# A change to a kernel

A Trainium2 kernel in raw Bass. Each change is traced through the code before it is run; then its result is given, and at the end why.

## The inputs

From the reference program:

~~~python
D_MODEL = 1024
BATCH = 1
SEQ = 256
DEPTH = 4
GRID_W = 64
CTX_LEN = 256
N_MIXERS = 3
N_RWKV = (DEPTH + 2) // 3
N_SSD = (DEPTH + 1) // 3
N_ATTN = DEPTH // 3
NORM_EPS = 1e-6
RW_HEAD = 64
RW_HEADS = D_MODEL // RW_HEAD
RW_DECAY_LORA = 64
RW_A_LORA = 64
RW_GATE_LORA = 128
RW_GN_EPS = 64e-5
SSD_INNER = 2 * D_MODEL
SSD_HEAD = 64
SSD_HEADS = SSD_INNER // SSD_HEAD
SSD_GROUPS = 8
SSD_STATE = 128
SSD_CONV = 3
SSD_CHUNK = 64
SSD_CONV_DIM = SSD_INNER + 2 * SSD_GROUPS * SSD_STATE
SSD_IN_DIM = SSD_INNER + SSD_CONV_DIM + 2 * SSD_HEADS
AT_HEADS = 16
AT_KV_HEADS = 4
AT_HEAD = 64
AT_WINDOW = 128
AT_BLOCK = 128
ROPE_BASE = 10000.0
FFN_DIM = 2816
FFN_CONV = 3
kernel_name = 'hybrid_rwkv_ssd_swa_flow_backbone'
~~~

The reference program's inputs, by name, type and shape:

~~~text
x: float32 [1, 256, 1024]
c: float32 [1, 1024]
ctx: float32 [1, 256, 1024]
c_ctx: float32 [1024]
ada_w: float32 [4, 1024, 6144]
ada_b: float32 [4, 6144]
norm1_g: float32 [4, 1024]
norm2_g: float32 [4, 1024]
ffn_w_in: float32 [4, 1024, 5632]
ffn_conv: float32 [4, 3, 5632]
ffn_w_out: float32 [4, 2816, 1024]
final_g: float32 [1024]
rw_mu: float32 [2, 6, 1024]
rw_wr: float32 [2, 1024, 1024]
rw_wk: float32 [2, 1024, 1024]
rw_wv: float32 [2, 1024, 1024]
rw_wo: float32 [2, 1024, 1024]
rw_w0: float32 [2, 2, 1024]
rw_w1: float32 [2, 2, 1024, 64]
rw_w2: float32 [2, 2, 64, 1024]
rw_a0: float32 [2, 2, 1024]
rw_a1: float32 [2, 2, 1024, 64]
rw_a2: float32 [2, 2, 64, 1024]
rw_g1: float32 [2, 1024, 128]
rw_g2: float32 [2, 128, 1024]
rw_kk: float32 [2, 1024]
rw_ka: float32 [2, 1024]
rw_rk: float32 [2, 16, 64]
rw_ln_g: float32 [2, 1024]
rw_ln_b: float32 [2, 1024]
ssd_w_in: float32 [1, 1024, 6208]
ssd_conv_w: float32 [1, 3, 4096]
ssd_conv_b: float32 [1, 4096]
ssd_dt_bias: float32 [1, 2, 32]
ssd_a_log: float32 [1, 2, 32]
ssd_d: float32 [1, 32]
ssd_norm_g: float32 [1, 2048]
ssd_w_out: float32 [1, 2048, 1024]
at_w_qkv: float32 [1, 1024, 1536]
at_w_o: float32 [1, 1024, 1024]
at_sink: float32 [1, 16]
~~~

## The kernel

This version passes the check below. Parts that the changes do not touch are left out, as marked.

~~~python
from contextlib import ExitStack, contextmanager
import math
import concourse.bass as bass
from concourse import mybir
P = 128
D = 1024
KD = D // P
CTX = 256
SEQ = 256
T = CTX + SEQ
SEG = 256
NCH = T // P
# ... lines 13 to 23 left out
Q = 64
# ... lines 25 to 27 left out
BLK = 16
# ... lines 29 to 39 left out
CONST = ["ident", "mean", "blk", "cent", "blkmean", "ones", "gi0", "gi1", "mean256", "si0", "si1"]
# ... lines 41 to 43 left out
class Counts:
# ... lines 45 to 47 left out
    def mark(self, sem, label, n=1):
        name = getname(sem)
        self.now[name] = self.now.get(name, 0) + n
        assert label is None or label not in self.marks, label
        if label is not None:
            self.marks[label] = (name, self.now[name], self.loop_name)
        return n
    def at(self, label, i=None, back=0):
        if self.draft is None:
            return 1
        name, value, loop = self.draft.marks[label]
        if loop is None:
            return value
        step, trips = self.draft.loops[loop][name]
        if i is None:
            return value + (trips - 1) * step
        value -= back * step
        assert value >= 1, (label, value)
        return i * step + value
    def here(self, sem, i=None):
        name = getname(sem)
# ... lines 69 to 75 left out
    def end(self, sem, stage):
        self.ends[(getname(sem), stage)] = self.now.get(getname(sem), 0)
    def ended(self, sem, stage):
        return 1 if self.draft is None else self.draft.ends.get((getname(sem), stage), 0)
# ... lines 80 to 86 left out
    def loop(self, eng, name, trips, start=0):
        before = dict(self.now)
# ... lines 89 to 92 left out
        for sem, v in list(self.now.items()):
            step = v - before.get(sem, 0)
            if step:
                self.loops.setdefault(name, {})[sem] = (step, trips)
                self.now[sem] = before.get(sem, 0) + trips * step
def getname(sem):
    return sem if isinstance(sem, str) else sem.name
def program(nc, a, out, draft, scratch, blocks_dram, layers=range(DEPTH), mixers=True, only=range(DEPTH)):
    C = Counts(draft)
    ctx = ExitStack()
    with ctx:
        def sb(name, *shape):
            return ctx.enter_context(nc.sbuf_tensor(name, [P, *shape], F32))
        def sem(name):
            return ctx.enter_context(nc.semaphore(name))
        PS = ctx.enter_context(nc.psum_tensor("PS", [P, 8, 512], F32))
# ... lines 109 to 111 left out
        WR = sb("WR", 2, 8, P)
        BIG = sb("BIG", 20480)
        WORK = sb("WORK", WORK_N)
# ... lines 115 to 117 left out
        MS = sb("MS", 2 * DEPTH + 1, KD, 2)
# ... lines 119 to 126 left out
        def const(name, n=1):
            c = CONST.index(name)
            return K[:, c * P:(c + n) * P]
# ... lines 130 to 132 left out
        pe_done = sem("pe_done")
        w_used = sem("w_used")
        act_done = sem("act_done")
        vec_done = sem("vec_done")
        pool_done = sem("pool_done")
        w_loaded = [sem(f"w_loaded{n}") for n in range(4)]
        w2_loaded = [sem(f"w2_loaded{n}") for n in range(4)]
        w2_used = sem("w2_used")
        ada_loaded = [sem(f"ada_loaded{s}") for s in range(4)]
        cond_loaded = sem("cond_loaded")
        half_loaded = [sem("half_loaded0"), sem("half_loaded1")]
        in_loaded = sem("in_loaded")
        vec_loaded = sem("vec_loaded")
        side_loaded = [sem(f"side_loaded{s}") for s in range(4)]
        stored = sem("stored")
        scratch_stored = sem("scratch_stored")
        gram_stored = sem("gram_stored")
        blocks_loaded = sem("blocks_loaded")
        inverse_stored = sem("inverse_stored")
        inverse_loaded = sem("inverse_loaded")
        loads_started = sem("loads_started")
        PROGRESS = (pe_done, w_used, act_done, vec_done, pool_done)
        pe, act, vec, pool, sp = nc.tensor, nc.scalar, nc.vector, nc.gpsimd, nc.sync
        def enter(eng, own, stage):
            for s in PROGRESS:
                if s not in own and C.ended(s, stage) > 0:
                    eng.wait_ge(s, C.ended(s, stage))
        def leave(own, stage):
            for s in own:
                C.end(s, stage)
        def v(ins, label=None, i=None):
            ins.then_inc(vec_done, C.mark(vec_done, label))
            vec.wait_ge(vec_done, C.here(vec_done, i))
        def lag(ins, label=None):
# ... lines 167 to 170 left out
        def s(ins, label=None, i=None):
            ins.then_inc(act_done, C.mark(act_done, label))
            if i is not None:
                act.wait_ge(act_done, C.here(act_done, i))
            elif C.draft is not None and C.here(act_done) > LEAD:
                act.wait_ge(act_done, C.here(act_done) - 1)
        def g(ins, label=None, i=None):
            ins.then_inc(pool_done, C.mark(pool_done, label))
            pool.wait_ge(pool_done, C.here(pool_done, i))
        def act_last():
            act.wait_ge(act_done, C.here(act_done))
# ... lines 182 to 184 left out
        def load_unit(i, label, *parts):
            slot = C.now.get("unit", 0) // 2 % 2
            slot_of[label] = slot
            for h in range(2):
# ... lines 189 to 191 left out
                for n, (dst, src) in enumerate(parts):
                    ks = slice(4 * h, min(4 * h + 4, src.shape[1]))
# ... lines 194 to 200 left out
        def use_unit(i, label, outs, rhs, nk, first, last, m=P, ready=None):
# ... lines 202 to 212 left out
        def two_units(labels, outs, rhs, ready):
# ... lines 214 to 217 left out
            for k in range(KD):
                pe.wait_ge(*ready(k))
                for n, label in enumerate(labels):
# ... lines 221 to 227 left out
        ST = BIG[:, 0:17 * P].rearrange("p (b c) -> p b c", c=P)
        XIN = WORK[:, 4096:8192].rearrange("p (c d) -> p c d", d=D)
        flat1 = lambda ap: ap.rearrange("(r c) -> r c", c=P)
        flat2 = lambda ap: ap.rearrange("a (r c) -> (a r) c", c=P)
        blocks = []
        for l in range(DEPTH):
            blocks.append([flat1(a["ada_b"][l]), flat1(a["norm1_g"][l]), flat1(a["norm2_g"][l])]
                          + ([flat1(a["final_g"])] if l == 0 else []))
            conv = flat2(a["ffn_conv"][l])
            blocks += [[conv[0:66]], [conv[66:132]]]
        for j in range(2):
            blocks.append([flat2(a["rw_mu"][j]), flat2(a["rw_w0"][j]), flat2(a["rw_a0"][j]), flat1(a["rw_kk"][j]),
                           flat1(a["rw_ka"][j]), flat1(a["rw_rk"][j].rearrange("h n -> (h n)")),
                           flat1(a["rw_ln_g"][j]), flat1(a["rw_ln_b"][j])])
        blocks.append([flat2(a["ssd_conv_w"][0]), flat1(a["ssd_conv_b"][0])])
        blocks.append([flat1(a["ssd_norm_g"][0])])
        B_RW, B_SSD, B_SSDN = 12, 14, 15
        CONDITION = ST[0:16, 16, :]
        nrows = [sum(x.shape[0] for x in b) for b in blocks]
        first_column = [sum(nrows[:b]) for b in range(len(blocks) + 1)]
        assert first_column[-1] <= 1200
        def columns(b, c0, n):
            return PV[:, bass.ds(c0 + first_column[b], n)]
        ADA = BIG[:, 4096:20480].rearrange("p (q k c) -> p q k c", q=4, k=KD)
        AW = WORK[:, 4096:8192]
        ACC = WORK[:, 8192:10240].rearrange("p (b s c) -> p b s c", b=2, s=2)
        ROWS = WORK[:, 10240:12288].rearrange("p (q c) -> p q c", q=4)
# ... lines 255 to 261 stand in the diff
                cond_loaded, C.mark(cond_loaded, None, 16))
            for n, name in enumerate(("c_ctx", "c")):
                src = a["c"][0] if n else a["c_ctx"]
                sp.dma_start(CONDITION[8 * n:8 * n + 8, :], flat1(src)).then_inc(
                    cond_loaded, C.mark(cond_loaded, "condition" if n else None, 16))
            w = rows(a["ada_w"][0])
            def load(q):
                sp.dma_start(ADA[:, q], w[:, :, q * 512:q * 512 + 512]).then_inc(
                    ada_loaded[q], C.mark(ada_loaded[q], f"ada.load{q}", 16))
            load(0)
            sp.dma_start(XIN[:, 0:2, :], a["ctx"][0].rearrange("(c p) d -> p c d", p=P)).then_inc(
# ... lines 273 to 288 stand in the diff
                w_used, C.mark(w_used, None, 4))
            def by_input(q):
                if q == 0:
                    pe.wait_ge(act_done, C.at("silu_c"))
                pe.wait_ge(ada_loaded[q], C.at(f"ada.load{q}"))
                for k in range(BY_VEC, KD):
                    pe.matmul(PS[0:2, q, :], SC[:, k, :], ADA[:, q, k, :], start=k == BY_VEC, stop=False)
            def by_sum(q):
                pe.wait_ge(vec_done, C.at(f"ada.acc{q}"))
                for n in range(2):
                    mm = pe.matmul(PS[0:2, q, :], E2[:, n:n + 2], ACC[:, q % 2, n, :], start=False, stop=n == 1)
                mm.then_inc(pe_done, C.mark(pe_done, f"ada.r{q}", LEAD if q == 0 else 1))
            def to_columns(q):
                pe.wait_ge(act_done, C.at(f"ada.row{q}"))
                for m in range(4):
                    mm = pe.transpose(PS[:, 4 if q < 3 else 1, 32 + 8 * q + 2 * m:34 + 8 * q + 2 * m], ROWS[0:2, q, m * P:m * P + P],
                                      const("ident")[0:2, 0:2])
                mm.then_inc(pe_done, C.mark(pe_done, f"ada.{q}"))
            def transposed(k):
                if k >= 3:
                    pe.wait_ge(act_done, C.at(f"x{k - 3}"))
                for c in range(NCH):
                    mm = pe.transpose(PS[:, 5 + k % 3, c * P:(c + 1) * P], XIN[:, c, k * P:(k + 1) * P], const("ident"))
                mm.then_inc(pe_done, C.mark(pe_done, f"xt{k}"))
            def params(n):
                pe.wait_ge(act_done, C.at(f"x{KD - 1}" if n < 3 else "par3"))
                for j in range(4):
                    b = PARAM_ORDER[4 * n + j]
                    mm = pe.transpose(PS[:, 5 + n % 3, j * P:j * P + nrows[b]], ST[0:nrows[b], b, :],
                                      const("ident")[0:nrows[b], 0:nrows[b]])
                mm.then_inc(pe_done, C.mark(pe_done, f"pt{n}"))
# ... lines 320 to 346 stand in the diff
            act.activation(SC[:, :, 0], PS[:, 4, 0:8], ACT.Silu).then_inc(act_done, C.mark(act_done, None, LEAD))
            s(act.activation(SC[:, :, 1], PS[:, 4, 8:16], ACT.Silu), "silu_c")
# ... lines 349 to 371 stand in the diff
                    by = SC[:, k, s:s + 1]
                    if k == 0:
                        v(vec.tensor_scalar(acc[:, s], src(k), by, None, ALU.mult), None, i)
                    else:
                        v(vec.scalar_tensor_tensor(acc[:, s], src(k), by, acc[:, s], ALU.mult, ALU.add),
                          label if (s, k) == (1, n - 1) else None, i)
        def start_vec():
            vec.memset(MC[:, :], 0.0).then_inc(vec_done, C.mark(vec_done, None, LEAD))
            vec.wait_ge(vec_done, LEAD)
            for n, value in enumerate((EPS, GN_EPS, MID, -MID, KK_EPS)):
                v(vec.memset(MC[:, n:n + 1], value))
            v(vec.memset(E2[:, :], 1.0))
            v(vec.memset(E2[:, 1:2], 0.0))
            v(vec.memset(MS[:, :, :, :], 0.0))
            vec.wait_ge(act_done, C.at("silu_c"))
            def sums(q):
                vec.wait_ge(ada_loaded[q], C.at(f"ada.load{q}"))
                if q >= 2:
                    vec.wait_ge(pe_done, C.at(f"ada.r{q - 2}"))
                over_inputs(ACC[:, q % 2], lambda k: ADA[:, q, k, :], f"ada.acc{q}", None, BY_VEC)
            sums(0)
# ... lines 393 to 399 stand in the diff
                first_rows(q)
            leave((vec_done,), "ada")
        def first_rows(q):
            vec.wait_ge(pe_done, C.at(f"ada.{q}"))
            mod_rows(0, 4 * q, 4, PS[:, 4 if q < 3 else 1, 32 + 8 * q:40 + 8 * q], None, None)
        def first_gain():
            first_rows(3)
            norm_gain(0, 0, "ada.gain")
        def mod_rows(l, tile, n, ps, label, i):
# ... lines 409 to 411 left out
        def norm_gain(l, n, label=None):
# ... lines 413 to 415 left out
        def square(dst, x, lo, label=None, i=None):
            v(vec.tensor_tensor(dst[:, lo:T], x, x, ALU.mult), label, i)
        def add_squares(src, lo, label=None, i=None):
            v(vec.tensor_tensor(SS[:, lo:T], SS[:, lo:T], src[:, lo:T], ALU.add), label, i)
# ... lines 420 to 433 left out
        def ride_pool(at, j):
            l, n = RIDES[at][j]
            for h in range(2):
# ... lines 437 to 439 left out
                pool.dma_start(AW[:, 2048 * h:2048 * h + 2048].rearrange("p (k c) -> p k c", k=4),
                               rows(a["ada_w"][l])[:, 4 * h:4 * h + 4, n * 512:n * 512 + 512]).then_inc(
                    half_loaded[h], C.mark(half_loaded[h], f"{at}.load{h}.{j}", 16))
# ... lines 443 to 446 left out
        def ride_sum(at, j, k0, k1):
            for k in range(k0, k1):
                if k % 4 == 0:
                    vec.wait_ge(half_loaded[k // 4], C.at(f"{at}.load{k // 4}.{j}"))
# ... lines 451 to 493 left out
        def half_mean_square(tag, n):
            o = halves(tag)[n][0]
            pe.wait_ge(vec_done, sums_ready(HALVED[tag], n))
            pe.matmul(PS[:, MS_BANK, o], const("mean"), SS[:, o], start=True, stop=False)
            pe.wait_ge(vec_done, C.at(f"{HALVED[tag]}.sq{n}"))
            label = f"{tag}.ms{n}"
            pe.matmul(PS[:, MS_BANK, o], const("mean"), SQB[:, o], start=False, stop=True).then_inc(
                pe_done, 1 if label in C.marks else C.mark(pe_done, label))
        def side_ended(eng, stage):
            for sem_ in (act_done, pool_done):
                if C.ended(sem_, stage) > 0:
                    eng.wait_ge(sem_, C.ended(sem_, stage))
        def last_halves(tag, units, rhs, r_last):
# ... lines 507 to 510 left out
            for n in range(2):
                o = halves(tag)[n][0]
                for j, (m, r, nk) in enumerate(units):
# ... lines 514 to 539 left out
        def first_halves(tag, units):
# ... lines 541 to 545 left out
            for n in range(2):
                o = halves(tag)[n][0]
                for j, (label, i, out, cols) in enumerate(units):
# ... lines 549 to 562 left out
        def half_norm_act(tag, prev, gain, shift):
            table(act, LOGS)
            act.wait_ge(vec_done, C.ended(vec_done, f"{prev}.front"))
            if C.ended(pool_done, prev) > 0:
                act.wait_ge(pool_done, C.ended(pool_done, prev))
            for n in range(2):
# ... lines 569 to 571 left out
                act_last()
                s(act.activation(RS[:, o], RS[:, o], ACT.Exp, scale=-0.5), f"{tag}.rs{n}")
                for k in BY_ACT:
                    act.wait_ge(vec_done, C.at(f"{tag}.t{k}{n}"))
                    s(act.activation(Hk[:, k, o], TMP[k][:, o], ACT.Identity, scale=MS[:, gain, k, sample:sample + 1],
# ... lines 577 to 586 left out
        def add_half(m, n, ps, l, which, added):
            o, sample = halves(added)[n]
            v(vec.scalar_tensor_tensor(X[:, m, o], ps[:, o], MOD[:, l, which * 8 + m, sample:sample + 1], X[:, m, o],
                                       ALU.mult, ALU.add))
            if m % 2 == 0:
                v(vec.tensor_tensor(XSQ[:, o], X[:, m, o], X[:, m, o], ALU.mult))
                v(vec.tensor_tensor(SS[:, o], SS[:, o], XSQ[:, o], ALU.add), f"{added}.ss{n}")
            else:
                v(vec.tensor_tensor(SQB[:, o], X[:, m, o], X[:, m, o], ALU.mult), f"{added}.sq{n}")
        def sums_ready(added, n):
            return C.at(f"{added}.ss{n}" if added in ("mo0", "mo2", "mo3") else f"{added}.sq{n}")
        def norm_pe(tag, prev, lo):
# ... lines 599 to 605 stand in the diff
                pe.wait_ge(vec_done, C.at(f"{added}.ss"))
                pe.matmul(PS[:, 0, lo:T], const("mean"), SS[:, lo:T], start=True, stop=False)
                pe.wait_ge(vec_done, C.at(f"{added}.sq"))
                mm = pe.matmul(PS[:, 0, lo:T], const("mean"), SQB[:, lo:T], start=False, stop=True)
            mm.then_inc(pe_done, C.mark(pe_done, f"{tag}.ms"))
            leave((pe_done, w_used), tag)
        def inverse_root(tag, lo):
            act.wait_ge(pe_done, C.at(f"{tag}.ms"))
            s(act.activation(RS[:, lo:T], PS[:, 0, lo:T], ACT.Ln, bias=MC[:, 0:1]))
            act_last()
            s(act.activation(RS[:, lo:T], RS[:, lo:T], ACT.Exp, scale=-0.5), f"{tag}.rs")
        def norm_act(tag, prev, lo, gain, shift, mixed=None):
# ... lines 618 to 620 left out
            if prev != "ada":
# ... lines 622 to 624 left out
            if prev == "ada":
                act.wait_ge(vec_done, C.at("ada.gain"))
            for k in range(KD) if mixed is not None else BY_ACT:
                act.wait_ge(vec_done, C.at(f"{tag}.t{k}"))
                for n in range(2):
                    if n == 0 and lo:
                        continue
                    s(act.activation(Hk[:, k, SEGS[n]], TMP[k][:, SEGS[n]], ACT.Identity,
                                     scale=MS[:, gain, k, n:n + 1], bias=shift(k, n)), f"{tag}.h{k}" if n else None)
                if mixed is not None:
                    act_last()
                    s(act.activation(mixed[:, k, :], Hk[:, k, :], ACT.Copy, scale=ONE_MINUS[:, k:k + 1]), f"{tag}.m{k}")
# ... lines 637 to 659 left out
        def mixing_norm_vec(l, prev, mixed):
# ... lines 661 to 667 left out
            for n in range(KD + behind):
# ... lines 669 to 679 left out
                if k >= 0:
                    vec.wait_ge(pool_done, C.at(f"{t}.e{k}"))
# ... lines 682 to 725 left out
        def raw_loaded(l, f, h, part):
            sems, slot = (w2_loaded, h) if in_second(f) else (w_loaded, slot_of[f"f{l}.w{f}{h}"])
            return sems[2 * slot + part], C.at(f"f{l}.w{f}{h}.{part}")
        def pair_used(l, f):
            return w2_used if in_second(f) else w_used
        def ffn_in_sp(l):
            w = rows(a["ffn_w_in"][l])
            def load_second(f):
                if f == 1:
                    for sem_, stage in ((act_done, f"mix{l}"), (pool_done, f"mix{l}"), (vec_done, f"mix{l}.front")):
                        if C.ended(sem_, stage) > 0:
                            sp.wait_ge(sem_, C.ended(sem_, stage))
                for h in range(2):
                    for part in range(2):
                        if f >= 3:
                            sp.wait_ge(w2_used, C.at(f"f{l}.{f - 2}." + ("D" if (h, part) == (1, 1) else "r3")))
                        sp.sem_inc(loads_started, 1)
                        sp.dma_start(W2[:, h, 4 * part:4 * part + 4, :],
                                     w[:, 4 * part:4 * part + 4, f * P + h * F:f * P + h * F + P]).then_inc(
                            w2_loaded[2 * h + part], C.mark(w2_loaded[2 * h + part], f"f{l}.w{f}{h}.{part}", 16))
# ... lines 746 to 814 left out
        def ffn_in_act(l):
# ... lines 816 to 818 left out
            def evict(f, bank, n0):
# ... lines 820 to 824 left out
                s(act.activation(EV[f % 2][:, n0:n0 + n, :], ps[:, 0:n, :], ACT.Copy), lab(f, "e" + bank))
            def centre(f, h):
# ... lines 827 to 834 left out
                s(act.activation(halves_of(CV[:, f % 2, h, :]), src, ACT.Copy, scale=tap(h, f)), lab(f, f"m{h}"))
# ... lines 836 to 852 left out
        def ffn_in_vec(l):
# ... lines 854 to 863 left out
            def sums(f):
                for h in range(2):
                    for part in range(2):
                        vec.wait_ge(*raw_loaded(l, f, h, part))
# ... lines 868 to 871 left out
                a11, a12, a21, a22 = (raw(l, f, h, 4 * part, 4 * part + nk) for h in range(2) for part in range(2))
# ... lines 873 to 936 left out
        def ffn_out_sp(l, w):
            def plain(m, r):
                load_unit(None, f"fo{l}.w{m}{r}", unit(w, 8 * r, FFN_K[r], m * P))
            def blocks(f):
                pair, r = divmod(f - NF, PARTS)
                nk = PART_K[r]
                for h in range(2):
                    if not in_second(f):
                        slot_of[f"f{l}.w{f}{h}"] = C.now.get("unit", 0) // 2 % 2
                    for part in range(2):
                        if in_second(f):
                            before_ = f - 2 if f > NF else NF - 1
                            sp.wait_ge(w2_used, C.at(f"f{l}.{before_}." + ("D" if (h, part) == (1, 1) else "r3")))
                            tile, loaded = W2[:, h], w2_loaded[2 * h + part]
                        else:
# ... lines 952 to 954 left out
                            tile, loaded = WR[:, slot], w_loaded[2 * slot + part]
                        k0 = NF // 2 * part + 4 * r
                        sp.sem_inc(loads_started, 1)
                        sp.dma_start(tile[:, 4 * part:4 * part + nk, :],
                                     w[:, k0:k0 + nk, (pair + 4 * h) * P:(pair + 4 * h + 1) * P]).then_inc(
                            loaded, C.mark(loaded, f"f{l}.w{f}{h}.{part}", 16))
            plain(3, 0)
            plain(3, 1)
            blocks(NF)
            plain(3, 2)
            for f in range(NF + 1, NF + NU_OUT):
                blocks(f)
# ... lines 967 to 982 left out
        def ffn_pe(l, lo):
# ... lines 984 to 992 left out
            for m in range(KD):
                if m >= 3:
                    pe.wait_ge(vec_done, part_done(f"fo{l}", m - 3))
                for r in range(3):
                    if (m, r) == (0, 2):
                        pe.wait_ge(vec_done, C.at(f"f{l}.g1"))
                    part(f"fo{l}", opened, lambda k: G[:, k, lo:T], m, r, FFN_BANKS[m], lo, 0, FFN_K[r], r == 2, FFN_K[r])
            leave((pe_done, w_used), f"ffn{l}")
        def ffn_out_pe(l):
# ... lines 1002 to 1017 left out
            def unit_of(f):
# ... lines 1019 to 1022 left out
                w_raw = lambda h, part: lambda k: raw(l, f, h, 4 * part + k)
# ... lines 1024 to 1044 left out
            for r in range(3):
                if r == 2:
                    pe.wait_ge(vec_done, C.at(lab(NF - 1, "g")))
                part(tag, opened, g, 3, r, 4, 0, 0, FFN_K[r], r == 2, FFN_K[r])
# ... lines 1049 to 1057 left out
            else:
                for r in range(3):
                    part(tag, opened, g, 7, r, 5, 0, 0, FFN_K[r], r == 2, FFN_K[r])
# ... lines 1061 to 1063 left out
        def ffn_out_act(l):
            lab = lambda f, name: f"f{l}.{f}.{name}"
            for pair in range(PAIRS):
                f = NF + PARTS * pair + PARTS - 1
                act.wait_ge(vec_done, C.at(lab(NF - 2 + pair, "cv") if pair < 2 else f"{part_tag(f'fo{l}', 2)}.x0"))
                for bank, n0 in (("A", EP1), ("B", EU2), ("C", EP5), ("D", EP4)):
# ... lines 1070 to 1072 left out
                    s(act.activation(EV[pair % 2][:, n0:n0 + n, :], ps[:, 0:n, :], ACT.Copy), lab(f, "e" + bank))
# ... lines 1074 to 1137 left out
        def ffn_pool(l, prev):
            if l + 1 == DEPTH:
                return
            enter(pool, (pool_done,), prev)
            for j in range(len(RIDES[f"f{l}"])):
                ride_pool(f"f{l}", j)
        def ffn_act(l, lo):
# ... lines 1145 to 1152 left out
            with C.loop(act, f"f{l}", NF // 2) as i:
                for q in range(2):
                    act.wait_ge(vec_done, C.at(f"f{l}.cwj", i))
                    for h in range(2):
# ... lines 1157 to 1159 left out
                        s(act.activation(CV[:, q, h, lo:T], PS[:, 2 * q + h, lo:T], ACT.Copy,
                                         scale=CWj[:, q, h, 1:2]), f"f{l}.c{q}{h}", i)
# ... lines 1162 to 1167 left out
        def taps(dst, src, w0, w2, lo, label=None, i=None):
# ... lines 1169 to 1190 left out
        def ffn_vec(l, lo):
# ... lines 1192 to 1196 left out
            v(vec.memset(SS, 0.0))
# ... lines 1198 to 1218 left out
        def residual(i, q, ps, l, which, lo, tag, m=None, src=None):
# ... lines 1220 to 1225 left out
            if q == 0:
                square(XSQ, X[:, m, lo:T], lo, None, i)
                add_squares(XSQ, lo, f"{tag}.ss", i)
            else:
                square(SQB, X[:, m, lo:T], lo, f"{tag}.sq", i)
        def parts_sp(tag, w, order):
            for m, r in order:
                load_unit(None, f"{tag}.w{m}{r}", unit(rows(w), 8 * r, 8, m * P))
        def part(tag, opened, rhs, m, r, bank, lo, k0, k1, last, nk=KD):
# ... lines 1235 to 1248 left out
        def parts_vec(tag, l, banks, r, lo, formed=None):
            v(vec.memset(SS, 0.0))
# ... lines 1251 to 1275 left out
        def end_pe():
            for h in range(2):
                for k in range(4):
                    pe.wait_ge(*normed("nf")(4 * h + k))
                    for c in range(2):
                        mm = pe.transpose(PS[:, 2 * h + c, k * P:(k + 1) * P],
                                          Hk[:, 4 * h + k, (2 + c) * P:(3 + c) * P], const("ident"))
                        if k == 3:
                            mm.then_inc(pe_done, C.mark(pe_done, f"out{c}{h}"))
        def end_act(prev):
            enter(act, (act_done,), prev)
            for h in range(2):
                for c in range(2):
                    act.wait_ge(pe_done, C.at(f"out{c}{h}"))
                    s(act.activation(OUT[:, c, h * 512:(h + 1) * 512], PS[:, 2 * h + c, :], ACT.Copy), f"o{c}{h}")
# ... lines 1291 to 1297 left out
        VTOK = BIG[:, 10240:11264].rearrange("p (c d) -> p c d", c=NCH)
# ... lines 1299 to 1310 left out
        MX, NM, RSUM, ES, RD = (SM[:, 4 * n:4 * n + 4].rearrange("p (u e) -> p u e", u=2) for n in range(5))
# ... lines 1312 to 1320 left out
        def attn_pool(l):
            enter(pool, (pool_done,), f"mix{l - 1}")
# ... lines 1323 to 1331 left out
        def attn_pe(l, lo):
# ... lines 1333 to 1350 left out
            def values(m):
                pe.wait_ge(act_done, C.at(f"qkv.e{10 + m}"))
                for c in range(NCH):
                    mm = pe.transpose(PS[:, 2 + m, c * P:(c + 1) * P], QKV[:, 10 + m, c * P:(c + 1) * P], const("ident"))
# ... lines 1355 to 1359 left out
            def scores(u):
# ... lines 1361 to 1370 left out
                if b >= 2:
                    kc, cut = CUT[b]
                    for e in range(2):
                        mm = pe.matmul(PS[:, bank + e, kc * P:(kc + 1) * P], const("ident"), cut, start=False, stop=True)
                mm.then_inc(pe_done, C.mark(pe_done, f"at.s{u}"))
            def transposed(u):
                pe.wait_ge(vec_done, C.at(f"at.dg{u}"))
                pe.wait_ge(act_done, C.at(f"at.pc{u - 1}" if u else f"at.ex{u}"))
                for kc in range(KEYS(AUNITS[u][1]) // P):
                    for e in range(2):
                        mm = pe.matmul(PS[:, 4 + e, kc * P:(kc + 1) * P], PX[:, u % 2, e, kc * P:(kc + 1) * P],
                                       DG[:, u % 2, e, :], start=True, stop=True)
                mm.then_inc(pe_done, C.mark(pe_done, f"at.pt{u}"))
# ... lines 1384 to 1395 left out
            def output(m, k0=0, k1=KD):
                part(f"mo{l}", opened, lambda k: AO[:, k, lo:T], m, 0, ATT_BANKS[m], lo, k0, k1, True)
# ... lines 1398 to 1414 left out
            for u, (m, b) in enumerate(AUNITS):
# ... lines 1416 to 1442 left out
        def attn_act(l, lo):
            enter(act, (act_done,), f"n1{l}")
            def evict(m, bank):
                act.wait_ge(w_used, C.at(f"qkv.w{m}.used"))
                s(act.activation(QKV[:, m, :], PS[:, bank, :], ACT.Copy), f"qkv.e{m}")
            def values(m):
                act.wait_ge(pe_done, C.at(f"vt{m}"))
                s(act.activation(VTOK[:, :, m * P:(m + 1) * P], PS[:, 2 + m, :].rearrange("p (c d) -> p c d", c=NCH),
                                 ACT.Copy), f"vtok{m}")
            def probabilities(u):
                nk, bank = KEYS(AUNITS[u][1]), 2 * (u % 2)
                act.wait_ge(vec_done, C.at(f"at.nm{u}"))
                for e in range(2):
                    s(act.activation(PX[:, u % 2, e, 0:nk], PS[:, bank + e, 0:nk], ACT.Exp, bias=NM[:, u % 2, e:e + 1],
                                     scale=0.125, accum_out=RSUM[:, u % 2, e:e + 1]), f"at.ex{u}" if e else None)
                s(act.activation(ES[:, u % 2, :], ES[:, u % 2, :], ACT.Exp), f"at.es{u}")
            def by_key(u):
# ... lines 1460 to 1463 left out
                s(act.activation(PT[:, u % 2, :, 0:nk], PS[:, 4:6, 0:nk], ACT.Copy), f"at.pc{u}")
# ... lines 1465 to 1469 left out
            for u, (m, b) in enumerate(AUNITS):
# ... lines 1471 to 1479 left out
        def attn_vec(l, lo):
# ... lines 1481 to 1501 left out
            def inverse_sums(u):
# ... lines 1503 to 1507 left out
                v(vec.tensor_tensor(DG[:, u % 2, :, :], const("ident").unsqueeze(1).broadcast_to([P, 2, P]),
# ... lines 1509 to 1515 left out
            for u, (m, b) in enumerate(AUNITS):
# ... lines 1517 to 1529 left out
        XT = BIG[:, 16384:17408].rearrange("p (c f) -> p c f", c=NCH)
        BT = BIG[:, 17408:17920].rearrange("p (c f) -> p c f", c=NCH)
        XDT = BIG[:, 17920:19968].rearrange("p (d c f) -> p d c f", d=2, c=NCH)
# ... lines 1533 to 1536 left out
        XTE = WORK[:, 0:2048].rearrange("p (d c f) -> p d c f", d=2, c=NCH)
        XS = [w.rearrange("p (m t) -> p m t", m=4) for w in (WORK[:, 2048:4096], WORK[:, 11936:13984])]
        ZS = [w.rearrange("p (m t) -> p m t", m=2) for w in (WORK[:, 4096:5120], WORK[:, 13984:15008])]
        CBM = WORK[:, 5120:6144].rearrange("p (d c t) -> p d c t", d=2, c=NCH)
        SEGM = WORK[:, 15008:17056].rearrange("p (c e t) -> p c e t", c=NCH, e=4)
# ... lines 1542 to 1546 left out
        DTT = WORK[:, 9728:9984].rearrange("p (c h) -> p c h", c=NCH)
        ACST = WORK[:, 9984:10240].rearrange("p (c h) -> p c h", c=NCH)
        TE = WORK[:, 10240:10272].rearrange("p (d c e) -> p d c e", d=2, c=NCH)
        CD = WORK[:, 10272:10304].rearrange("p (d c e) -> p d c e", d=2, c=NCH)
        NACS = WORK[:, 6144:6400].rearrange("p (c h) -> p c h", c=NCH)
# ... lines 1552 to 1563 left out
        def chunk_ends(rows4, d):
            return rows4.rearrange("p e (c t) -> p c e t", c=NCH)[:, :, :, END[d]]
        def input_bank(n, q):
            return 4 + q if n == 0 and q in (2, 3) else q % 2
        def ssd_pool(l):
            enter(pool, (pool_done,), f"mix{l - 1}")
# ... lines 1570 to 1574 left out
            pool.dma_start(ALOG, a["ssd_a_log"][0].rearrange("d h -> (d h)").unsqueeze(1)).then_inc(
                side_loaded[1], C.mark(side_loaded[1], "ssd.params", 16))
            enter(pool, (pool_done,), f"n1{l}")
# ... lines 1578 to 1581 left out
            def load(g):
                pool.dma_start(ACB[:, :, :].rearrange("p (d e) t -> p d e t", d=2),
                               by_group[g].partition_broadcast(P)).then_inc(
                    side_loaded[2], C.mark(side_loaded[2], f"s{g}.acb", 16))
            load(0)
            for n in range(GROUPS):
                pool.wait_ge(act_done, C.at(f"s{n}.te"))
                for d in range(2):
                    pool.wait_ge(vec_done, C.at(f"s{n}.xdt{d}"))
                    g(pool.tensor_tensor(XTE[:, d, :, :].rearrange("p c (e f) -> p c e f", e=4),
                                         XDT[:, d, :, :].rearrange("p c (e f) -> p c e f", e=4),
                                         TE[:, d, :, :].unsqueeze(3).broadcast_to([P, NCH, 4, 64]), ALU.mult),
# ... lines 1594 to 1599 left out
                if n + 1 < GROUPS:
                    pool.wait_ge(vec_done, C.at(f"s{n}.min3"))
                    load(n + 1)
                for c in range(1, NCH - 1):
# ... lines 1604 to 1608 left out
            leave((pool_done,), f"mix{l}")
        def ssd_sp(l):
# ... lines 1611 to 1619 left out
            sp.wait_ge(pool_done, C.at(f"s{GROUPS - 2}.fsc1"))
# ... lines 1621 to 1624 left out
        def ssd_pe(l, lo):
# ... lines 1626 to 1632 left out
            def transposes(n):
                xs = XS[n % 2]
                for q, bank in enumerate((6, 7, 2)):
# ... lines 1636 to 1642 left out
                    for c in range(NCH):
                        mm = pe.transpose(PS[:, bank, c * P:(c + 1) * P], xs[:, q, c * P:(c + 1) * P], const("ident"))
# ... lines 1645 to 1647 left out
                for c in range(NCH):
                    cs = slice(c * P, (c + 1) * P)
                    mm = pe.matmul(PS[:, 6, cs], xs[:, 2, cs], xs[:, 3, cs], start=True, stop=True)
                done(mm, f"s{n}.cb")
            def chunk(n, c):
                for d in range(2):
                    ch = ORDER[d][c]
                    if c < NCH - 1:
                        if c:
                            pe.wait_ge(vec_done, C.at(f"s{n}.st{c - 1}{d}"))
                        else:
                            pe.wait_ge(pool_done, C.at(f"s{n}.xte{d}"))
                            pe.wait_ge(act_done, C.at(f"s{n}.bt"))
                            if n:
                                pe.wait_ge(vec_done, C.at(f"s{n - 1}.st{NCH - 2}{d}"))
# ... lines 1663 to 1673 left out
                    if c:
                        if c == 1:
                            pe.wait_ge(pool_done, C.at(f"s{n}.fsc{d}"))
# ... lines 1677 to 1680 left out
            def mean_square(n):
# ... lines 1682 to 1684 left out
                for m in range(2):
                    mm = pe.matmul(PS[:, 7, :], const("mean256"), SQG[:, m, :], start=m == 0, stop=m == 1)
# ... lines 1687 to 1692 left out
            for n, src in ((3, DTw[6]), (4, DTw[7])):
                for c in range(NCH):
                    mm = pe.transpose(PS[:, n, c * 64:(c + 1) * 64], src[:, c * P:(c + 1) * P],
                                      const("ident")[0:64, 0:64])
# ... lines 1697 to 1702 left out
            def output(m, r, k0=0, k1=KD):
                part(f"mo{l}", opened, lambda k: YB[:, k, lo:T], m, r, SSD_BANKS[m], lo, k0, k1, r == 1)
# ... lines 1705 to 1757 left out
        def ssd_act(l, lo):
# ... lines 1759 to 1761 left out
            act_last()
            s(act.activation(DTw[1], DTw[1], ACT.Exp, scale=-1.0), "ssd.e")
            act.wait_ge(side_loaded[1], C.at("ssd.params"))
            s(act.activation(ALOG, ALOG, ACT.Exp), "ssd.a")
            cw = columns(B_SSD, 0, P).rearrange("p (k m) -> p k m", k=4)
            def centre(n, q):
# ... lines 1768 to 1771 left out
                if n >= 2 and q == 3:
                    act.wait_ge(pool_done, C.at(f"s{n - 2}.fsc1"))
                s(act.activation(XS[n % 2][:, q, :], PS[:, input_bank(n, q), :], ACT.Identity, scale=cw[:, 1, m:m + 1],
# ... lines 1775 to 1784 left out
            def by_token(n):
                for q in range(2):
# ... lines 1787 to 1789 left out
                    s(act.activation(XT[:, :, q * P:(q + 1) * P], PS[:, 6 + q, :].rearrange("p (c f) -> p c f", c=NCH),
                                     ACT.Copy), f"s{n}.xtok{q}")
                act.wait_ge(pe_done, C.at(f"s{n}.xt2"))
                s(act.activation(BT[:, :, :], PS[:, 2, :].rearrange("p (c f) -> p c f", c=NCH), ACT.Copy), f"s{n}.bt")
# ... lines 1794 to 1812 left out
            def from_starts(n):
                if n:
                    act.wait_ge(pe_done, C.at(f"s{n - 1}.yo31"))
                    act.wait_ge(pool_done, C.at(f"s{n - 1}.dec21"))
# ... lines 1817 to 1820 left out
            def squares(n):
                act.wait_ge(vec_done, C.at(f"s{n}.yz"))
                s(act.activation(SQG[:, :, :], YT_[:, :, :], ACT.Square), f"s{n}.sq")
            def scale(n):
# ... lines 1825 to 1828 left out
                act_last()
                s(act.activation(RSG, RSG, ACT.Exp, scale=-0.5), f"s{n}.rs")
# ... lines 1831 to 1838 left out
            for n in range(GROUPS):
# ... lines 1840 to 1847 left out
                if n:
                    scale(n - 1)
# ... lines 1850 to 1863 left out
            scale(GROUPS - 1)
            leave((act_done,), f"mix{l}")
        def ssd_vec(l, lo):
            enter(vec, (vec_done,), f"n1{l}")
            Z, E, R, S, S2, Q_, DT, AC_ = DTw
            vec.wait_ge(side_loaded[1], C.at("ssd.params"))
# ... lines 1870 to 1900 left out
            def to_ends(n):
                vec.wait_ge(side_loaded[2], C.at(f"s{n}.acb"))
                if n:
                    vec.wait_ge(pool_done, C.at(f"s{n - 1}.xte1"))
# ... lines 1905 to 1934 left out
            def state(n, c):
                for d in range(2):
                    vec.wait_ge(pe_done, C.at(f"s{n}.yo{c}{d}"))
                    if c:
                        vec.wait_ge(pool_done, C.at(f"s{n}.dec{c}{d}"))
# ... lines 1940 to 2033 left out
        WS, US, SP = ([work(Q) for _ in range(2)] for _ in range(3))
# ... lines 2035 to 2133 left out
        def rwkv_sp(l):
# ... lines 2135 to 2154 left out
            def grams_out(i, s_):
                for d in range(2):
                    sp.wait_ge(act_done, C.at(f"{t}.{2 * i + d}.n{s_}"))
                if i:
                    sp.wait_ge(blocks_loaded, C.at(f"{t}.t{i - 1}.blocks{s_}"))
# ... lines 2160 to 2170 left out
            def inverse_out(i, s_):
                sp.wait_ge(pool_done if i or s_ else vec_done, C.at(f"{t}.t{i}.ib{s_}"))
# ... lines 2173 to 2202 left out
        def rwkv_pe(l, lo):
# ... lines 2204 to 2224 left out
            def grams(i, s, d):
# ... lines 2226 to 2231 left out
                pe.wait_ge(pool_done, C.at(f"{t}.t{i}.ar{s}"))
# ... lines 2233 to 2462 left out
        def rwkv_act(l, lo):
# ... lines 2464 to 2467 left out
            def kf(n):
                if n:
                    act.wait_ge(vec_done, C.at(f"{t}.t{n - 1}.ad1"))
                    act.wait_ge(pool_done, C.at(f"{t}.t{n - 1}.ar1"))
# ... lines 2472 to 2583 left out
        def rwkv_pool(l):
# ... lines 2585 to 2605 left out
            def block_inverse(i, s_):
                ps = HALF[s_]
                pool.wait_ge(blocks_loaded, C.at(f"{t}.t{i}.blocks{s_}"))
                g(pool.memset(BTN[ps, 0:BLK * BLK:BLK + 1], 1.0))
                for j_ in range(1, BLK - 1):
                    shape = [Q, BLK - 1 - j_, j_]
# ... lines 2612 to 2620 left out
        def rwkv_vec(l, lo):
# ... lines 2622 to 2624 left out
            def used(n, part="used"):
                vec.wait_ge(w_used, C.at(f"{t}.{LAST_UNIT[PROJ[n][0]]}.{part}"))
# ... lines 2627 to 2676 left out
            def scan(n, d):
                vec.wait_ge(act_done, C.at(f"{t}.t{n}.s{d}"))
                if n:
                    vec.wait_ge(pool_done, C.at(f"{t}.t{n - 1}.ar1"))
# ... lines 2681 to 2724 left out
            def first_inverse(i, s_):
                ps = HALF[s_]
                vec.wait_ge(blocks_loaded, C.at(f"{t}.t{i}.blocks{s_}"))
                v(vec.memset(BTN[ps, 0:BLK * BLK:BLK + 1], 1.0))
                for j_ in range(1, BLK - 1):
                    shape = [Q, BLK - 1 - j_, j_]
# ... lines 2731 to 2944 left out
~~~

## The check

Each version is built for the chip and then run in the instruction-level simulator with its race detector on. The run must end, and the outputs must be finite and agree with the reference within bounds. A version can fail by a data race, a semaphore race, a deadlock, NaN or inf, wrong values, a read of memory that it has not written, or a refusal by the build. The simulator fills memory that was never written with NaN and refuses most reads of bytes that still belong to an earlier tile.

## Change 1, to the kernel above

~~~diff
--- before.py
+++ after.py
@@ -255,7 +255,8 @@
         SS, XSQ, SQB = (WORK[:, n:n + T] for n in (12288, 12800, 13312))
         XSQS = [WORK[:, 13824 + T * k:13824 + T * k + T] for k in range(KD)]
         ABANK = 7
-        BY_VEC = 5
+        BY_VEC = 4
+        MSQ = XSQS[2][:, 0:NCH]
         PARAM_ORDER = [0, 12] + [b for b in range(16) if b not in (0, 12)]
         def start_sp():
             sp.dma_start(K[:, 0:2 * P], a["consts"][:, 0:2 * P]).then_inc(
@@ -273,16 +274,20 @@
                 in_loaded, C.mark(in_loaded, None, 16))
             sp.dma_start(XIN[:, 2:4, :], a["x"][0].rearrange("(c p) d -> p c d", p=P)).then_inc(
                 in_loaded, C.mark(in_loaded, "inputs", 16))
-            for q in range(1, 4):
-                load(q)
+            def params(order, label):
+                for b in order:
+                    r = 0
+                    for n, part in enumerate(blocks[b]):
+                        sp.dma_start(ST[r:r + part.shape[0], b, :], part).then_inc(
+                            vec_loaded, C.mark(vec_loaded, label if (b, n) == (order[-1], len(blocks[b]) - 1) else None, 16))
+                        r += part.shape[0]
+            load(1)
+            load(2)
+            params(PARAM_ORDER[:4], "params0")
+            load(3)
             sp.dma_start(K[:, 2 * P:], a["consts"][:, 2 * P:]).then_inc(
                 vec_loaded, C.mark(vec_loaded, None, 16))
-            for b in PARAM_ORDER:
-                r = 0
-                for n, part in enumerate(blocks[b]):
-                    sp.dma_start(ST[r:r + part.shape[0], b, :], part).then_inc(
-                        vec_loaded, C.mark(vec_loaded, "params" if (b, n) == (15, len(blocks[b]) - 1) else None, 16))
-                    r += part.shape[0]
+            params(PARAM_ORDER[4:], "params")
         def start_pe():
             pe.wait_ge(cond_loaded, C.at("condition"))
             pe.transpose(PS[:, 4, 0:16], CONDITION, const("ident")[0:16, 0:16]).then_inc(
@@ -320,27 +325,28 @@
             by_input(0)
             by_sum(0)
             pe.wait_ge(in_loaded, C.at("inputs"))
-            for k in range(KD):
+            for k in range(3):
                 transposed(k)
             to_columns(0)
             by_input(1)
+            for k in range(3, KD):
+                transposed(k)
+            norm_pe("n10", "ada", 0)
             by_sum(1)
-            norm_pe("n10", "ada", 0)
             by_input(2)
             to_columns(1)
             by_sum(2)
-            pe.wait_ge(vec_loaded, C.at("params"))
-            for n in range(4):
-                params(n)
+            pe.wait_ge(vec_loaded, C.at("params0"))
+            params(0)
             by_input(3)
             to_columns(2)
             by_sum(3)
             to_columns(3)
             leave((pe_done, w_used), "ada")
+            pe.wait_ge(vec_loaded, C.at("params"))
+            for n in range(1, 4):
+                params(n)
         def start_pool():
-            for k in range(1, KD):
-                pool.wait_ge(act_done, C.at(f"xs{k}"))
-                g(pool.tensor_tensor(SS, XSQS[0] if k == 1 else SS, XSQS[k], ALU.add), "ada.ss" if k == KD - 1 else None)
             leave((pool_done,), "ada")
         def start_act():
             act.wait_ge(w_used, 2)
@@ -349,23 +355,37 @@
             def row(q):
                 act.wait_ge(pe_done, C.at(f"ada.r{q}"))
                 s(act.activation(ROWS[0:2, q, :], PS[0:2, q, :], ACT.Copy), f"ada.row{q}")
+            def token_squares(c):
+                act_last()
+                s(act.activation(WORK[:, 13824:14848], XIN[:, c, :], ACT.Square, accum_out=MSQ[:, c:c + 1]))
+            act.wait_ge(in_loaded, C.at("inputs"))
+            token_squares(0)
+            token_squares(1)
             row(0)
+            token_squares(2)
+            token_squares(3)
+            act_last()
+            for c in range(NCH):
+                s(act.activation(SS[:, c * P:c * P + P], const("ident"), ACT.Copy, scale=MSQ[:, c:c + 1]),
+                  "ada.ss" if c == NCH - 1 else None)
             for k in range(KD):
                 act.wait_ge(pe_done, C.at(f"xt{k}"))
-                s(act.activation(XSQS[k], PS[:, 5 + k % 3, :], ACT.Square), f"xs{k}")
                 s(act.activation(X[:, k, :], PS[:, 5 + k % 3, :], ACT.Copy), f"x{k}")
             row(1)
             table(act, LOGS)
             inverse_root("n10", 0)
             row(2)
-            for n in range(4):
+            def params(n):
                 act.wait_ge(pe_done, C.at(f"pt{n}"))
                 for j in range(4):
                     b = PARAM_ORDER[4 * n + j]
                     s(act.activation(columns(b, 0, nrows[b]), PS[:, 5 + n % 3, j * P:j * P + nrows[b]], ACT.Copy),
                       f"par{4 * n + j}")
+            params(0)
             row(3)
             leave((act_done,), "ada")
+            for n in range(1, 4):
+                params(n)
         def over_inputs(acc, src, label, i, n=KD):
             for s in range(2):
                 for k in range(n):
@@ -393,7 +413,7 @@
             sums(1)
             sums(2)
             sums(3)
-            vec.wait_ge(act_done, C.at("par15"))
+            vec.wait_ge(act_done, C.at("par3"))
             v(vec.tensor_copy(MS[:, 2 * DEPTH, :, 1], columns(0, 64, 8)))
             vec.wait_ge(pe_done, C.at("ada.2"))
             for q in range(3):
@@ -599,7 +619,7 @@
             if tag in HALVED:
                 return
             if prev == "ada":
-                pe.wait_ge(pool_done, C.at("ada.ss"))
+                pe.wait_ge(act_done, C.at("ada.ss"))
                 mm = pe.matmul(PS[:, 0, lo:T], const("mean"), SS[:, lo:T], start=True, stop=True)
             else:
                 added = prev.replace("ffn", "fo").replace("mix", "mo")
~~~

### Trace

1. Hunks in order.
 - `BY_VEC` goes from 5 to 4. `MSQ` is new at `XSQS[2][:, 0:NCH]`, which is WORK 14848 to 14852.
 - `start_sp`: loads 1 and 2, then four parameter blocks labelled `"params0"`, then load 3, the rest of K, and twelve blocks labelled `"params"`. All parameter DMAs and the K DMA raise `vec_loaded`.
 - `start_pe`: transposes are split 3 and 5, the norm moves ahead of `by_sum(1)`, `params(0)` waits for `"params0"`, and `params(1..3)` move after `leave`.
 - `start_pool`: the sum over XSQS goes away.
 - `start_act`: token squares from XIN into WORK 13824:14848 with `accum_out` to MSQ, then SS built from ident times MSQ; `params(1..3)` go after `leave`.
 - `start_vec` waits for par3 instead of par15. `norm_pe` waits on `act_done` for `"ada.ss"`.

2. Is the new mean square the right number? XIN[p, c] is token c*128+p with 1024 features. Square with `accum_out` gives MSQ[p, c], the token's sum of squares. SS[:, c*P:c*P+P] is ident scaled per partition by MSQ[:, c], a diagonal block. The matmul against `const("mean")` sums over partitions, so every output row holds that token's sum times the mean matrix entry. The earlier SS held sums over eight feature blocks and met the same matrix, so the same factor applies. Values agree.

3. Do the new operands overlap or race within ScalarE? The dump is 13824:14848 and MSQ starts at 14848, one past it. SS is 12288:12800, ROWS 10240:12288 and ACC 8192:10240, all disjoint. WORK reaches at least 17056 by SEGM. Each `token_squares` begins with `act_last()`, ordering the four writes of the dump. Another `act_last()` precedes the copies that take MSQ as scale; the Trainium skill's VectorE page measures a ScalarE accumulator output read stale as the next scale. XIN is covered by `act.wait_ge(in_loaded, C.at("inputs"))`, the final value of `in_loaded`. Ident is in K[:, 0:2P], loaded before the condition. Closed.

4. Removed producers: who still needs the pool's `"ada.ss"` or `xs{k}`? The printed reader is in `norm_pe`, now on `act_done`, and the label is marked by the act copy with c equal to 3. `transposed(k)` waits for `x{k-3}`, which is still marked. The pool's `leave` records zero, and `enter` skips zero. Closed for printed lines.

5. Does the reordered PE stream deadlock with ScalarE and VectorE? PE: r0, transposes 0 to 2, then `to_columns(0)` waits for row0. ACT does squares 0 and 1, row 0, squares 2 and 3, SS, then x0 to x7. Transpose 3 waits for x0, transpose 7 for x4; all come. `norm_pe` waits for ada.ss, before x0 on ACT. `by_sum(1)` waits for acc1 from VectorE, which needs only load1. ACT then takes row 1, the inverse root (ms is issued before `by_sum(1)`), and row 2 after r2. VectorE sums(2) needs r0 and sums(3) needs r1. `params(0)` on PE waits for x7, done; ACT `params(0)` precedes row 3, and PE issues pt0 before `by_sum(3)`. `params(3)` waits for par3, from ACT `params(0)`. No cycle.

6. PSUM: by_input(1) opens a group in bank 1 that by_sum(1) closes later. Between them transposes write banks 5 to 7 and the norm writes bank 0. Bank 0's ada row was read by ACT as row0, and `to_columns(0)` has waited for that on the same PE queue. `to_columns(3)` writes bank 1 after row1 has been waited for in `to_columns(1)`. Nothing clears the open group. `BY_VEC` of 4 gives VectorE k 0 to 3 and PE 4 to 7, start at k equal to BY_VEC; the split stays complete.

7. Which block does VectorE read after par3? `columns(0, 64, 8)` is in block 0, first in `PARAM_ORDER`, evicted as par0. Block 0 has 48+8+8+8 = 72 rows, so column 64 is final_g. par3 covers it.

8. Is the wait for `"params0"` sound? The issuing lines are `params(PARAM_ORDER[:4], "params0")`, `load(3)`, the K DMA with `vec_loaded, C.mark(vec_loaded, None, 16)`, and `params(PARAM_ORDER[4:], "params")`. Order [0, 12, 1, 2]: block 0 has four parts, block 12 eight, blocks 1 and 2 one each, fourteen DMAs. With no earlier printed use, the value of `"params0"` is 14*16 = 224. The K DMA raises the semaphore to 240, and later parts carry it on.
 SP issues all of these with no wait between. PE waits only for `vec_loaded >= 224`. Is 224 reachable before the fourteen have landed? The Trainium skill's DMA page says completion is not FIFO per issuing engine, and that a wait for an intermediate multiple of 16 may be met by a later DMA's increments when both in flight share one semaphore. The K DMA or any of the later blocks can supply increments in place of those that an earlier part still owes. For instance, block 2's 66-row DMA can be unfinished while K's early engine completions land. Nothing printed closes this.

9. Did the earlier version have such a wait? Its only printed use of `vec_loaded` was `"params"`, marked on the last part of block 15, the last DMA issued: the full count, for which all must have landed. `cond_loaded` and `in_loaded` are also awaited at their final totals, and `ada_loaded`, `w_loaded` and `w2_loaded` have one semaphore per slot or part. The intermediate wait is new. By consequence the transposes in `params(0)` may read ST rows being written, but the wait itself comes first as the ambiguous object.

10. Moving `params(1..3)` past `leave`: the recorded ends for PE and ACT no longer cover their reads of ST (BIG 0:2176), banks 5 to 7, or the PV writes. Whether later stages rewrite BIG or those banks before that depends on lines of `rwkv_pe`, `rwkv_act` and `mixing_norm_vec` that are left out. This stays open and the verdict does not rest on it.

11. Weighing: arithmetic, operands, PSUM groups and the cyclic order all close. The wait of step 8 is met structurally on every build, since the increments from K and the later blocks are never ordered after PE's wait. A detector of semaphore races should report it at `pe.wait_ge(vec_loaded, C.at("params0"))`, before any possible hazard of step 10, which is later in the program. A data race on ST is the lesser alternative. The forecast is a semaphore race.

Verdict before the run: it fails with a semaphore race (chance of passing: 12 in 100).

### Result

The version failed with a semaphore race.

~~~text
SemaphoreRace: PE (I-5605) waits for semaphore $122 vec_loaded >= 224, which can be met by SP (I-60) (incremented it to 16), SP (I-61) (incremented it to 32), SP (I-62) (incremented it to 48), SP (I-63) (incremented it to 64), SP (I-64) (incremented it to 80), SP (I-65) (incremented it to 96), SP (I-66) (incremented it to 112), SP (I-67) (incremented it to 128), SP (I-68) (incremented it to 144), SP (I-69) (incremented it to 160), SP (I-70) (incremented it to 176), SP (I-71) (incremented it to 192), SP (I-72) (incremented it to 208), SP (I-73) (incremented it to 224) and also by SP (I-88) (incremented it to 448), SP (I-89) (incremented it to 464), SP (I-90) (incremented it to 480), SP (I-91) (incremented it to 496), SP (I-92) (incremented it to 512), SP (I-93) (incremented it to 528), SP (I-94) (incremented it to 544), SP (I-95) (incremented it to 560), SP (I-96) (incremented it to 576),
~~~

## Trying a fix

Step 8 found this: `"params0"` asks `vec_loaded` for 224, the fourteen increments of I-60 to I-73. The message, cut at its end, also names I-88 to I-96, increments of later blocks. The first group needs its own semaphore; `"params"` then awaits the rest's full total.

~~~diff
--- before.py
+++ after.py
@@ -144,4 +144,5 @@
         in_loaded = sem("in_loaded")
         vec_loaded = sem("vec_loaded")
+        params_loaded = sem("params_loaded")
         side_loaded = [sem(f"side_loaded{s}") for s in range(4)]
         stored = sem("stored")
@@ -275,18 +276,18 @@
             sp.dma_start(XIN[:, 2:4, :], a["x"][0].rearrange("(c p) d -> p c d", p=P)).then_inc(
                 in_loaded, C.mark(in_loaded, "inputs", 16))
-            def params(order, label):
+            def params(order, loaded, label):
                 for b in order:
                     r = 0
                     for n, part in enumerate(blocks[b]):
                         sp.dma_start(ST[r:r + part.shape[0], b, :], part).then_inc(
-                            vec_loaded, C.mark(vec_loaded, label if (b, n) == (order[-1], len(blocks[b]) - 1) else None, 16))
+                            loaded, C.mark(loaded, label if (b, n) == (order[-1], len(blocks[b]) - 1) else None, 16))
                         r += part.shape[0]
             load(1)
             load(2)
-            params(PARAM_ORDER[:4], "params0")
+            params(PARAM_ORDER[:4], params_loaded, "params0")
             load(3)
             sp.dma_start(K[:, 2 * P:], a["consts"][:, 2 * P:]).then_inc(
                 vec_loaded, C.mark(vec_loaded, None, 16))
-            params(PARAM_ORDER[4:], "params")
+            params(PARAM_ORDER[4:], vec_loaded, "params")
         def start_pe():
             pe.wait_ge(cond_loaded, C.at("condition"))
@@ -337,5 +338,5 @@
             to_columns(1)
             by_sum(2)
-            pe.wait_ge(vec_loaded, C.at("params0"))
+            pe.wait_ge(params_loaded, C.at("params0"))
             params(0)
             by_input(3)
~~~

`params_loaded` receives exactly fourteen increments and is awaited at 224, so no later DMA can meet the wait. `vec_loaded` drops to 27 increments, 432, awaited at that total. One more semaphore is needed, probably within the limit. The main risk is step 10: PE reads `ST` after `leave`, so a left-out writer of BIG that only enters after "ada" could race. That race would have been hidden so far. Chance of passing: 72 in 100.

The patched version passed the check.

The run confirms that 224 counted on a semaphore of their own closes the race, and that step 10's open reads of `ST`, the risk the forecast named, raised no fault in the check; the patched version was not run on a chip. It cures the fault, gives up one semaphore and no overlap, and keeps the early `params(0)`.

## Why change 1 failed

A wait for at least a count is sound when each increment it did not count is ordered after the wait, or after the increments it counted. Neither holds here: SP issues the later DMAs without waiting for PE or for the fourteen, and by the Trainium skill's DMA page, completion is not FIFO per issuing engine. By that page a chip could read stale `ST` rows in `params(0)`; not run on one. Before the change the wait on `"params"` took the full count.

The trace in hindsight. Step 8 decided it, and its count of fourteen parts holds. It also named the K transfer as able to supply missing increments; the printed part of the message lists I-88 onward, so that particular pair is not shown, though the DMA page supports early engine completions filling the count.

Step 9's final totals for the other semaphores rest partly on lines left out. Step 10 left open the moved `params(1..3)`, whose later readers and writers are left out. The patched version keeps that move and passed, so the check found no fault there; nothing is settled for a chip.

To carry over. When a change waits for an early part of a series of DMAs, check whether later DMAs raise the same semaphore without being ordered after that wait or after the increments it counts. If they do, the intermediate count does not prove that the early part has landed. A semaphore of its own, a wait for the full count, or holding the later DMAs until the early part has landed mends it.
